# A change to a kernel

A Trainium2 kernel in raw Bass. Each change is traced through the code before it is run; then its result is given, and at the end why.

## The inputs

From the reference program:

~~~python
D_MODEL = 1024
BATCH = 1
SEQ = 256
DEPTH = 1
MIX = D_MODEL // 2
GM_CHUNK = 128
GM_GROUPS = 4
GM_GW = MIX // GM_GROUPS
CONV_WIDTH = 4
LRU_BLOCKS = 8
LRU_BW = MIX // LRU_BLOCKS
LRU_C = 8.0
N_HEADS = 8
HEAD_DIM = MIX // N_HEADS
N_KV = 2
HPG = N_HEADS // N_KV
CMP_LEN = 32
CMP_STRIDE = 16
SLC_LEN = 64
SLC_TOPN = 8
WIN = 512
Q_BLOCK = 128
NSA_Q = N_HEADS * HEAD_DIM
NSA_KV = N_KV * HEAD_DIM
POOL_WINDOWS = (2, 4, 8, 16)
POOL_GROUPS = len(POOL_WINDOWS)
POOL_GW = MIX // POOL_GROUPS
N_BRANCH = 4
N_GROUPS = 4
EXPERTS_PER_GROUP = 4
N_EXPERTS = N_GROUPS * EXPERTS_PER_GROUP
EXPERT_TOPK = 2
D_EXPERT = D_MODEL // 2
EPS = 1e-6
NEG_INF = -1e30
FORCE_SCORE = 1e6
IN_SPLITS = (MIX, MIX, MIX, MIX, NSA_Q, 6 * NSA_KV, 3 * N_HEADS, MIX, N_BRANCH * D_MODEL)
N_IN = sum(IN_SPLITS)
_gather_bg = jax.vmap(jax.vmap(_gather_blocks))
DEPTH_2 = 2
CHUNK = 64
HEAD_DIM_2 = 64
NORM_EPS = 1e-6
D_RWKV = D_MODEL // 2
N_RWKV_HEADS = D_RWKV // HEAD_DIM_2
D_CONV = D_MODEL // 2
def setup_inputs(seed=0):
    out = dict(first_inputs(seed))
    for name, value in second_inputs(seed + 1).items():
        if name != "x":
            out[name + "_2"] = value
    return out
def setup_inputs(seed=0):
    import zlib
    import numpy as np
    out = dict(_drawn_inputs(seed))
    spreads = {}
    factors = {'gm_norm_g': 8.0,
     'gm_b': 2.703,
     'lru_ba': 8.0,
     'lru_bx': 8.0,
     'cmp_pe': 8.0,
     'pool_scale': 2.914,
     'router_b_expert': 4.842,
     'a_lnx_g_2': 4.844,
     'a_lnx_b_2': 3.607,
     'b_ln_g_2': 3.477,
     'b_ln_b_2': 3.665,
     'c_q_norm_g_2': 7.591,
     'c_k_norm_g_2': 8.0,
     'router_b_group': 8.0}
    for name, (base, spread) in spreads.items():
        noise = np.random.default_rng([zlib.crc32(name.encode()), seed]).standard_normal(out[name].shape)
        drawn = base * np.exp(spread * noise) if base else spread * noise
        out[name] = jnp.asarray(drawn.astype(out[name].dtype))
    for name, factor in factors.items():
        out[name] = (out[name] * factor).astype(out[name].dtype)
    return out
~~~

## The kernel

This version passes the check below. Parts that the changes do not touch are left out, as marked.

~~~python
import numpy as np
import concourse.bass as bass
from concourse import mybir
from contextlib import ExitStack
FP32 = mybir.dt.float32
BF16 = mybir.dt.bfloat16
F32R = mybir.dt.float32r
ACT = mybir.ActivationFunctionType
ALU = mybir.AluOpType
AX = mybir.AxisListType
P = 128
D = 1024
T = 256
KD = D // P
# ... lines 15 to 17 left out
UNIT = 2048
# ... lines 19 to 21 left out
RING = 6
# ... lines 23 to 25 left out
N_HEADS, N_TYPES = 8, 3
N_CMP = 15
N_FOX = 16
# ... lines 29 to 108 left out
def pack(parts, given):
    out = np.zeros((P, sum(w for _, w in parts)), np.float32)
    table, _ = offsets(parts)
# ... lines 112 to 122 left out
def lay_out(a):
# ... lines 124 to 160 left out
    two = lambda v: np.concatenate([v, v]).reshape(P, 1)
# ... lines 162 to 173 left out
def build(nc, x_t, stream, small_1, cmp_w1, small_2, consts, out):
    n_units = stream.shape[0]
    assert n_units % RING == 0
    with ExitStack() as ctx:
# ... lines 178 to 180 left out
        def S(name):
            if name not in sems:
                sems[name] = ctx.enter_context(nc.semaphore("s_" + name))
            return sems[name]
        ring = sb("ring", [P, RING, UNIT])
# ... lines 186 to 188 left out
        X = sb("X", [P, KD, T])
        H = sb("H", [P, KD, T])
        SQ = sb("SQ", [P, KD, T])
        rstd = sb("rstd", [P, T])
# ... lines 193 to 203 left out
        bank = [ctx.enter_context(nc.psum_tensor(f"bank{n}", [P, 512], FP32)) for n in range(8)]
        def C(name, *dims):
            a, w = OFF_C[name]
            return con[:, a:a + w]
# ... lines 208 to 213 left out
        def tiles(ap, n):
            return ap.rearrange("p (m t) -> p m t", m=n)
# ... lines 216 to 223 left out
        cut = Carve(arena, ARENA)
# ... lines 225 to 228 left out
        mg = tiles(cut(4 * KD * T), 4 * KD)
        after_mg = cut.at
# ... lines 231 to 237 stand in the diff
        cw1_flat = cut(2 * 32 * HD)
# ... lines 239 to 245 stand in the diff
        late = arena[:, after_mg - 16 * T:after_mg]
# ... lines 247 to 249 left out
        v_c = cut(2 * HD)
# ... lines 251 to 260 stand in the diff
        gsum, rt_w2 = route[:, 56:64], route[:, 286:288]
        cut = Carve(arena, ARENA)
        kkt, qt, kh, bh = (tiles(cut(MT * T), MT) for _ in range(4))
        bon, gup = (tiles(cut(MT * T), MT) for _ in range(2))
        glu = tiles(cut(MT * 288), MT)
        cacc, ctmp = (tiles(cut(MT * T), MT) for _ in range(2))
# ... lines 267 to 271 left out
        cut = Carve(arena, ARENA, phase)
# ... lines 273 to 283 left out
        cut = Carve(arena, ARENA)
        fq = tiles(cut(2 * KD * T), 2 * KD)
        f_sq, f_rs = (tiles(cut(2 * 2 * T), 2) for _ in range(2))
        f_v = tiles(cut(TT * D), TT)
# ... lines 288 to 294 stand in the diff
            return tiny[:, at:at + width]
# ... lines 296 to 303 left out
        GROUPS = (["u0", "u1", "v0", "v1", "ga0", "ga1", "re0", "re1", "q0", "q1", "kvc", "ks", "vs", "kw", "vw",
                   "g24", "xd0", "xd1"] + [f"mg{n}" for n in range(16)])
        GI = {name: n for n, name in enumerate(GROUPS)}
        PARTS = ["ks", "kw", "g24"]
        FULL, unit = {}, 0
# ... lines 309 to 322 left out
        N_SLOTS = N_HEADS * N_TYPES
# ... lines 324 to 330 left out
        for name in GI:
            if FULL[name][0] in ("ab", "c"):
                FULL[name] = ("unit_used", D_UNITS[FULL[name][0]] + FULL[name][1])
        STEP0, SPLIT0 = {"moe": 0}, {"moe": 0}
        for n in range(4):
            STEP0[f"ffn{n}"] = MOE_STEPS + n * FFN_STEPS
# ... lines 337 to 345 stand in the diff
        def split_order(name, steps, eng, split, use):
            def trip(used, first, static, i=None, half=None):
                split(first, static, i)
                use(used, static % 2, half)
# ... lines 350 to 359 left out
            use(steps - 1, (steps - 1) % 2)
# ... lines 361 to 370 stand in the diff
            sp.dma_start(X[:, :, :], x_t.rearrange("(k p) t -> p k t", p=P)).then_inc(S("x"), 16)
            def load(s, unit):
                sp.dma_start(ring[:, s, :], unit.rearrange("a p n -> (a p) n")).then_inc(S(f"unit{s}"), 16)
# ... lines 374 to 380 left out
            with sp.Fori(0, n_units // RING - 1) as i:
                for s in range(RING):
                    sp.wait_ge(S("unit_used"), i * RING + s + 1)
                    load(s, stream[bass.ds(i * RING + (RING + s), 1), :, :])
            sp.wait_ge(S("out"), 1)
            sp.dma_start(out.rearrange("(k p) t -> p k t", p=P), X[:, :, :]).then_inc(S("stored"), 16)
            sp.wait_ge(S("stored"), 16)
        @block.gpsimd
        def _(pool):
            chain = [0]
            def link(ins):
                chain[0] += 1
                ins.then_inc(S("pool_chain"), 1)
                pool.wait_ge(S("pool_chain"), chain[0])
# ... lines 395 to 399 left out
            pool.wait_ge(S("proj_free"), GI["xd1"] + 1)
            link(pool.tensor_tensor(win_a[:, :, 1:16 + T], xd[:, :, 1:16 + T], xd[:, :, 0:15 + T], ALU.add))
            src, dst = win_a, win_b
            for m, w in enumerate(WINDOWS):
                if m < MT - 1:
                    link(pool.tensor_tensor(dst[:, m + 1:, w:16 + T], src[:, m + 1:, w:16 + T],
                                            src[:, m + 1:, 0:16 + T - w], ALU.add))
                first = C("pool_n").rearrange("p (m t) -> p m t", m=4)[:, m, :]
                link(pool.tensor_tensor(first_cols[:, m, :], src[:, m, 16:32], first, ALU.mult))
                link(pool.tensor_scalar(src[:, m, 16:16 + T], src[:, m, 16:16 + T], 1.0 / w, None, ALU.mult))
                link(pool.tensor_copy(src[:, m, 16:32], first_cols[:, m, :]))
# ... lines 411 to 417 stand in the diff
                b = h % 2
# ... lines 419 to 421 left out
                m = C("mask3")
# ... lines 423 to 426 left out
        def _(act):
            chain = [0]
            def link(ins):
                chain[0] += 1
# ... lines 431 to 437 stand in the diff
                src = bank[5 + n % 2][:, 0:dst.free_size()]
                if len(dst.shape) == 3:
                    src = tiles(src, dst.shape[1])
                act.activation(dst, src, func, scale=scale).then_inc(S("proj_free"), 1)
            def root_mean(name, scale=1.0 / D, eps=0, width=T):
# ... lines 443 to 468 left out
            act.wait_ge(S("proj_free"), GI["v1"] + 1)
            for t in range(TT):
                link(act.activation(tiles(v_junk, 2)[:, t, :], v1[:, t, :], ACT.Square, accum_out=v_ss[:, t:t + 1]))
            act.wait_ge(S("con"), 16)
            act.activation(v_rstd, v_ss, ACT.Sqrt, bias=C("eps")[:, 0:1], scale=1.0 / MIX).then_inc(S("v_sums"), 1)
# ... lines 474 to 487 stand in the diff
                act.wait_ge(S("pt_full"), n + 1)
                if n >= 2:
# ... lines 490 to 496 stand in the diff
                if j == 1:
                    act.wait_ge(S("side_full"), SI["hid"] + 1)
                    act.activation(hid_c[:, :, 0:N_CMP], tiles(bank[7][:, 0:32], 2)[:, :, 0:N_CMP], gelu).then_inc(S("side_free"), 1)
                if j == 2:
                    act.wait_ge(S("lam_abs"), 1)
                    act.activation(lam_z, lam_t, ACT.Exp, scale=-1.0).then_inc(S("lam_z"), 1)
                    act.wait_ge(S("lam_u"), 1)
                    act.activation(lam_l, lam_t, ACT.Ln).then_inc(S("lam_l"), 1)
                if j in (7, 8, 9, 10):
                    name, dst, bias = (("wa0", th_r, hb_a), ("wa1", th_r, hb_a), ("wx0", th_i, hb_x),
                                       ("wx1", th_i, hb_x))[j - 7]
                    act.wait_ge(S("side_full"), SI[name] + 1)
                    for t in range(2):
                        m = 2 * (j % 2 == 0) + t
                        ins = act.activation(dst[:, m, :], bank[7][:, t * T:(t + 1) * T], ACT.Tanh,
                                             bias=bias[:, m:m + 1], scale=0.5)
                    ins.then_inc(S("side_free"), 1)
                if j in (11, 12):
                    name = f"po{j - 11}"
                    act.wait_ge(S("side_full"), SI[name] + 1)
                    for t in range(2):
                        m = 2 * (j - 11) + t
                        ins = act.activation(yd[:, m, :], bank[7][:, t * T:(t + 1) * T], ACT.Copy,
                                             scale=P1("pool_s")[:, m:m + 1])
                    ins.then_inc(S("side_free"), 1)
                if j == 13:
                    act.wait_ge(S("log_a"), 1)
                    act.activation(th_i[:, :, :], th_r[:, :, :], ACT.Tanh).then_inc(S("tanh_l"), 1)
                    act.activation(th_r[:, :, :], th_r[:, :, :], ACT.Exp).then_inc(S("decay"), 1)
                if j == 15:
                    act.wait_ge(S("e_ok"), 1)
                    act.activation(e_b[:, :, :], e_b[:, :, :], ACT.Sqrt).then_inc(S("e_root"), 1)
# ... lines 529 to 536 stand in the diff
                lap = 16 * (unit // RING + 1)
                act.wait_ge(S(f"unit{unit % RING}"), lap if i is None else i * 16 + lap)
                act.wait_ge(S("unit_used"), n + (D_UNITS[name] - SPLIT + 1))
                act.activation(w_hi[:, unit % SPLIT, :], ring[:, unit % RING, :], ACT.Copy).then_inc(S("w_hi"), 1)
# ... lines 541 to 543 left out
            def h_rounded(n):
                for k in range(KD):
                    act.wait_ge(S("normed"), n * KD + k + 1)
                    act.activation(h_hi[:, k, :], H[:, k, :], ACT.Copy).then_inc(S("h_hi"), 1)
# ... lines 548 to 554 left out
            act.activation(gsum, gsum, ACT.Exp).then_inc(S("rt_e"), 1)
            act.wait_ge(S("rt_2"), 1)
            act.activation(rt_w2, rt_w2, ACT.Exp).then_inc(S("rt_e"), 1)
            def silu_steps(name, steps):
                u0 = D_UNITS[name]
                def use(s, parity, half=None):
                    act.wait_ge(S("unit_used"), u0 + 2 if isinstance(s, int) and s == 0 else s * 3 + (u0 + 1))
                    act.activation(sil[parity], tiles(bank[4 + 2 * parity][:, :], 2), ACT.Silu)\
                       .then_inc(S("silu_done"), 1)
                split_order(name, steps, act, lambda n, static, i=None: split(name, n, static, i), use)
            silu_steps("moe", MOE_STEPS)
            act.wait_ge(S("out_1"), 1)
# ... lines 567 to 583 stand in the diff
                h_rounded(3 + (first - 3) // 2)
                silu_steps(f"ffn{n}", FFN_STEPS)
# ... lines 586 to 596 left out
            act.activation(pp[0:HD, 12, :], pp[0:HD, 12, :], ACT.Tanh).then_inc(S("lora_in"), 1)
            act.activation(pp[:, 13, :], pp[:, 13, :], ACT.Tanh, scale=0.5).then_inc(S("lora_in"), 1)
# ... lines 599 to 602 left out
            for m in range(MT):
                act.activation(lw[:, m, :], bank[m // 2][:, (m % 2) * T:(m % 2 + 1) * T], ACT.Tanh,
                               bias=hd_base[:, m:m + 1], scale=0.5).then_inc(S("lora_out"), 1)
            for m in range(MT):
                act.activation(rate[:, m, :], bank[2 + m // 2][:, (m % 2) * T:(m % 2 + 1) * T], ACT.Tanh,
                               bias=hi_base[:, m:m + 1], scale=0.5).then_inc(S("lora_out"), 1)
            for n in range(2, 6):
                evac(f"ab{n}", pr[:, 2 * n:2 * n + 2, 1:1 + T], ACT.Copy)
            for n in range(2):
                act.wait_ge(S("side_full"), SI[f"gu{n}"] + 1)
                act.activation(gup[:, 2 * n:2 * n + 2, :], tiles(bank[7][:, :], 2), ACT.Copy).then_inc(S("side_free"), 1)
# ... lines 614 to 618 left out
            act.activation(e_p[:, :, :], e_p[:, :, :], ACT.Exp).then_inc(S("exps"), 1)
            act.activation(e_n[:, :, :], cum_l[:, :, :], ACT.Exp, scale=-1.0).then_inc(S("exps"), 1)
            act.wait_ge(S("kk_used"), 1)
            act.activation(e_l[:, :, :], cum_l[:, :, :], ACT.Exp).then_inc(S("exps"), 1)
# ... lines 623 to 645 left out
            act.activation(e_mean, bank[7][:, 0:T], ACT.Copy, scale=1.0 / MIX).then_inc(S("side_free"), 1)
            act.wait_ge(S("ln_centered"), 1)
            act.activation(ctmp[:, :, :], cacc[:, :, :], ACT.Square).then_inc(S("ln_sq"), 1)
            root_mean("ln2", scale=1.0 / MIX, eps=2)
            act.wait_ge(S("ln_scaled"), 1)
            for m in range(MT):
                act.activation(H[:, MT + m, :], cacc[:, m, :], ACT.Silu, bias=P2("ln_b")[:, m:m + 1],
                               scale=P2("ln_g")[:, m:m + 1]).then_inc(S("y_conv"), 1)
            act.wait_ge(S("unit_used"), D_UNITS["ab_out"] + 1)
# ... lines 655 to 665 left out
            for n in range(8):
                act.wait_ge(S(FULL[f"c{n}"][0]), FULL[f"c{n}"][1])
                if n >= 2:
                    act.wait_ge(S("side_full"), SI[f"hs{n - 2}"] + 1)
                act.activation(f_sq[:, n % 2, :], bank[5 + GI[f"c{n}"] % 2][:, :], ACT.Square).then_inc(S("f_sq"), 1)
# ... lines 671 to 677 left out
            act.activation(fe[0:N_FOX, :], fa[0:N_FOX, :], ACT.Exp, scale=-1.0).then_inc(S("f_exp"), 1)
            act.wait_ge(S("f_one"), 1)
            act.activation(fl[0:N_FOX, :], fa[0:N_FOX, :], ACT.Ln).then_inc(S("f_log"), 1)
            for n in range(8):
                act.wait_ge(S("side_full"), SI[f"cb{n}"] + 1)
                act.activation(f_cum[:, 2 * n:2 * n + 2, :], tiles(bank[7][:, :], 2), ACT.Copy).then_inc(S("side_free"), 1)
            def fox_slot(n):
# ... lines 685 to 703 stand in the diff
            ffn(3, 13)
        @block.vector
        def _(dve):
            chain = [0]
            def link(ins):
                chain[0] += 1
                ins.then_inc(S("dve_chain"), 1)
                dve.wait_ge(S("dve_chain"), chain[0])
            def h_left(nth):
                for half in range(2):
                    ks = slice(4 * half, 4 * half + 4)
                    dve.wait_ge(S("h_hi"), nth * KD + 4 * half + 4)
# ... lines 716 to 725 left out
            def norm(n, side, gain, dst):
                dve.wait_ge(S("side_free"), SI[side] + 1)
                link(dve.reciprocal(rstd[:, :], rstd[:, :]))
                for k in range(KD):
                    dve.scalar_tensor_tensor(dst[:, k, :], X[:, k, :], gain[:, k:k + 1], rstd[:, :], ALU.mult,
                                             ALU.mult).then_inc(S("normed"), 1)
# ... lines 732 to 742 left out
            dve.wait_ge(S("proj_free"), GI["kvc"] + 1)
# ... lines 744 to 796 left out
            def soft_2(n):
                b, h, kind = n % 2, n // 3, n % 3
                dve.wait_ge(S("exp_done"), 2 * (n + 1))
                inv = inv_sum[:, 2 * b:2 * b + 2]
                link(dve.reciprocal(inv, row_sum[:, 2 * b:2 * b + 2]))
                link(dve.tensor_tensor(inv, inv, gates3[:, :, 3 * h + kind], ALU.mult))
                for t in range(TT):
                    i = inv[:, t:t + 1]
                    if kind == 0:
                        w = p_cmp[:, t * P:t * P + N_CMP]
# ... lines 807 to 813 stand in the diff
                link(dve.tensor_scalar(xc[:, m, :], rec[:, m, 0:T], w[:, m:m + 1], P1("conv_b")[:, m:m + 1],
# ... lines 815 to 848 left out
            def recur_3():
                dve.wait_ge(S("e_root"), 1)
                link(dve.scalar_tensor_tensor(xc[:, :, :], e_b[:, :, :], 0.5, xc[:, :, :], ALU.mult, ALU.mult))
                for m in range(MT):
# ... lines 853 to 859 stand in the diff
                    compressed()
                    lam_1()
                if j == 3:
                    lam_2()
                if 3 <= j <= 6:
                    conv(j - 3)
                if j == 12:
                    recur_1()
                if j == 14:
                    recur_2()
                if j == 15:
                    recur_3()
            def run_slot(n):
                if n < N_SLOTS:
# ... lines 874 to 881 stand in the diff
            for n in range(4):
                for half in range(2):
                    unit = 2 * n + half
                    dve.wait_ge(S("unit_used"), D_UNITS["branch"] + unit + 1)
                    for b in range(2):
                        d0 = 4 * half + 2 * b
                        dst = SQ if n == 0 else H
# ... lines 889 to 894 left out
            dve.tensor_scalar(H[:, :, :], SQ[:, :, :], 0.5, None, ALU.mult).then_inc(S("merged"), 1)
            def add_square(name, dst, src=None):
                for n in range(SQUARE):
                    dve.wait_ge(S("unit_used"), D_UNITS[name] + n + 1)
# ... lines 899 to 962 left out
            def hid_steps(name, steps, experts=False):
                s0 = STEP0[name]
                def use(s, parity, half=None):
                    dve.wait_ge(S("silu_done"), s + (s0 + 1))
                    up = tiles(bank[5 + 2 * parity][:, :], 2)
                    dve.tensor_tensor(hid, sil[parity], up, ALU.mult).then_inc(S("hid_32"), 1)
# ... lines 969 to 982 left out
            dve.wait_ge(S("unit_used"), D_UNITS["moe"] + 3 * MOE_STEPS)
# ... lines 984 to 987 left out
            norm(2, "norm2", P1("nf"), X)
            def add_normed(n, gain_index, half):
                gain = P2("n")[:, gain_index * KD:(gain_index + 1) * KD]
                if half:
                    link(dve.tensor_scalar(half_gain, gain, 0.5, None, ALU.mult))
# ... lines 993 to 1004 stand in the diff
                pre_norm(first, 6 * layer + place)
# ... lines 1006 to 1010 left out
            dve.wait_ge(S("normed"), 3 * KD)
# ... lines 1012 to 1015 left out
            def shift(n):
                dve.wait_ge(S("proj_free"), GI[f"ab{n}"] + 1)
                two = slice(2 * n, 2 * n + 2)
# ... lines 1019 to 1084 left out
            def conv_taps(count):
                for k in range(taps_done[0], min(taps_done[0] + count, CONV_B)):
                    for m in range(MT):
                        w = P2("conv_w")[:, MT * k + m:MT * k + m + 1]
                        src = glu[:, m, k:k + T]
# ... lines 1090 to 1177 left out
            def head_norm(n):
                dve.wait_ge(S("side_free"), SI[f"hs{n}"] + 1)
                link(dve.reciprocal(f_rs[:, n % 2, :], f_rs[:, n % 2, :]))
                gain = qg8 if n < 4 else P2("kg")
# ... lines 1182 to 1207 left out
            def fox_slot(n):
                if n < N_FOX:
# ... lines 1210 to 1214 left out
                    dve.tensor_tensor(fat_s[:, b, :], bank[b][:, 0:384], f_mc[:, b, :], ALU.add).then_inc(S("fsc_free"), 1)
# ... lines 1216 to 1220 left out
                if 1 <= n <= N_FOX:
                    b = (n - 1) % 2
                    dve.wait_ge(S("fexp_done"), 2 * n)
# ... lines 1224 to 1240 stand in the diff
            dve.tensor_copy(half_gain, half_gain).then_inc(S("out"), 1)
        @block.tensor
        def _(pe):
            def unit_ready(n, count=None):
                pe.wait_ge(S(f"unit{n % RING}"), 16 * (n // RING + 1) if count is None else count)
                return ring[:, n % RING, :].rearrange("p (k n) -> p k n", k=KD)
            def side_begin(name):
                if SI[name]:
                    pe.wait_ge(S("side_free"), SI[name])
# ... lines 1250 to 1257 stand in the diff
                n = GI[name]
                if n >= 2:
                    pe.wait_ge(S("proj_free"), n - 1)
                return bank[5 + n % 2]
            def project(ps, weights, src=H):
                for k in range(KD):
                    ins = pe.matmul(ps, weights(k), src[:, k, :], start=(k == 0), stop=(k == KD - 1))
                return ins
            def project_tokens(ps, weights, width):
                for t in range(TT):
                    for k in range(KD):
# ... lines 1269 to 1278 stand in the diff
            for name in ("u0", "u1", "v0", "v1", "ga0", "ga1", "re0", "re1", "q0", "q1", "kvc"):
                ps, w = group_begin(name), unit_ready(FULL[name][1] - 1)
                if name[0] == "v":
                    project_tokens(ps, lambda k: w[:, k, :], UC).then_inc(S("unit_used"), 1)
                else:
                    unit_channels(ps, w)
            for k_name, v_name in (("ks", "vs"), ("kw", "vw")):
# ... lines 1286 to 1292 left out
                project_tokens(ps, lambda k: w[:, k, P:2 * P], P).then_inc(S("unit_used"), 1)
            pe.wait_ge(S("sm1"), 16)
            w_gate = P1("w_gate").rearrange("p (k n) -> p k n", k=KD)
            project_tokens(group_begin("g24"), lambda k: w_gate[:, k, :], 24).then_inc(S("part_full"), 1)
# ... lines 1297 to 1332 left out
            def pairs(name, w, src, ready, count):
                ps = side_begin(name)
                pe.wait_ge(S(ready), count)
                for t in range(2):
# ... lines 1337 to 1343 stand in the diff
                    compress_hidden()
                if j == 3:
                    compress_out()
                if j in (7, 8):
                    pairs(f"wa{j - 7}", wa, xc, "xc", MT)
                if j in (9, 10):
# ... lines 1350 to 1356 stand in the diff
                ps = bank[n % 2]
# ... lines 1358 to 1369 left out
            def turn(n):
                pe.wait_ge(S("p_ok"), n + 1)
# ... lines 1372 to 1378 stand in the diff
            def values(n):
# ... lines 1380 to 1387 stand in the diff
                    ins = pe.matmul(o, v_c[:, g * HD:(g + 1) * HD], w[:, 0:T], start=True, stop=False)
                else:
                    v = vn[:, kind - 1, :].rearrange("p (t d) -> p t d", t=TT)[:, :, g * HD:(g + 1) * HD]
                    pe.matmul(o, v[:, 0, :], w[:, 0:T], start=False, stop=False)
                    ins = pe.matmul(o[:, P:T], v[:, 1, :], w[:, T:T + P], start=False, stop=(kind == 2))
                ins.then_inc(S("pv_done"), 1)
# ... lines 1394 to 1403 stand in the diff
                pe.wait_ge(S(ready[n][0]), ready[n][1])
                if n == 3:
                    pe.wait_ge(S("side_free"), SI["po1"] + 1)
                src = y
                for half in range(2):
# ... lines 1409 to 1418 left out
                    ins.then_inc(S("unit_used"), 1)
            def square(name, src, ready, count):
                pe.wait_ge(S(ready), count)
                for n in range(SQUARE):
# ... lines 1423 to 1425 left out
                    ins.then_inc(S("unit_used"), 1)
# ... lines 1427 to 1429 left out
            pe.wait_ge(S("normed"), 2 * KD)
            w_route = P1("w_route").rearrange("p (k n) -> p k n", k=KD)
            project_tokens(bank[7], lambda k: w_route[:, k, :], 20).then_inc(S("side_full"), 1)
            def gated(name, steps, last_side, nth):
# ... lines 1434 to 1437 left out
                def halves(ps, w, x_hi, x_lo, terms, first, h_ready=False):
# ... lines 1439 to 1502 left out
            def pre_norm(n):
                norm_sums(n, f"n{n}")
                pe.wait_ge(S("normed"), (3 + (n - 3) // 2 + 1) * KD)
# ... lines 1506 to 1511 left out
            def ab_unit(n):
                unit_channels(group_begin(f"ab{n}"), unit_ready(FULL[f"ab{n}"][1] - 1))
# ... lines 1514 to 1520 stand in the diff
                for m in range(MT):
                    ins = pe.matmul(bank[2 * half + m // 2][:, (m % 2) * T:(m % 2 + 1) * T],
# ... lines 1523 to 1535 left out
            def head_sums(name, src, ready, count):
                ps = side_begin(name)
                pe.wait_ge(S(ready), count)
                pe.matmul(ps[:, :], C("head1"), src, start=True, stop=True).then_inc(S("side_full"), 1)
# ... lines 1540 to 1665 left out
            project(ps[0:N_FOX, 0:T], lambda k: w_f[:, k, :]).then_inc(S("side_full"), 1)
            for n in range(8, 12):
                ps, w = group_begin(f"c{n}"), unit_ready(FULL[f"c{n}"][1] - 1)
                project_tokens(ps, lambda k: w[:, k, :], UC).then_inc(S("unit_used"), 1)
            pe.wait_ge(S("f_cum"), 1)
            for n in range(8):
                ps = side_begin(f"cb{n}")
                for c in range(2):
                    h = 2 * n + c
                    pick = C("ident")[0:N_FOX, h:h + 1].to_broadcast([N_FOX, P])
                    ins = pe.matmul(ps[:, c * T:(c + 1) * T], pick, fc[0:N_FOX, :], start=True, stop=True)
# ... lines 1677 to 1683 stand in the diff
                    if n >= 2:
                        pe.wait_ge(S("fsc_free"), n - 1)
                    for t in range(TT):
# ... lines 1687 to 1712 stand in the diff
INPUTS = ["x_t", "stream", "small_1", "cmp_w1", "small_2", "consts"]
# ... lines 1714 to 1727 left out
~~~

## The check

Each version is built for the chip and then run in the instruction-level simulator with its race detector on. The run must end, and the outputs must be finite and agree with the reference within bounds. A version can fail by a data race, a semaphore race, a deadlock, NaN or inf, wrong values, a read of memory that it has not written, or a refusal by the build. The simulator fills memory that was never written with NaN and refuses most reads of bytes that still belong to an earlier tile.

## Change 1, to the kernel above

~~~diff
--- before.py
+++ after.py
@@ -231,7 +231,8 @@
         q1 = tiles(cut(MT * T), MT)
         xd = tiles(cut(MT * (16 + T)), MT)
         rec = tiles(cut(MT * 260), MT)
-        kvc = tiles(cut(2 * T), 2)
+        kvc_flat = cut(2 * T)
+        kvc = tiles(kvc_flat, 2)
         kd = tiles(cut(4 * T), 4)
         vn = tiles(cut(2 * TT * P), 2)
         v1 = tiles(cut(TT * MIX), TT)
@@ -239,7 +240,8 @@
         cw1 = cw1_flat.rearrange("p (c l e) -> p c l e", c=2, l=32)
         xc, th_r, th_i, e_b = (tiles(cw1_flat[:, n * 1024:(n + 1) * 1024], MT) for n in range(4))
         att_sp = cut(4 * 384)
-        att_s, att_p = tiles(att_sp[:, 0:768], 2), tiles(att_sp[:, 768:1536], 2)
+        att_s = tiles(att_sp[:, 0:768], 2)
+        att_p = [att_sp[:, 768:1152], att_sp[:, 1152:1536], kvc_flat[:, 0:384]]
         att_t = tiles(cut(2 * 384), 2)
         p_cmp = cut(2 * P)
         kpe = att_sp[:, 0:2 * 32 * 16].rearrange("p (c l n) -> p c l n", c=2, l=32)
@@ -251,10 +253,10 @@
         gates3 = tiles(cut(TT * 24), TT)
         v_junk = SQ[:, 4:8, :].rearrange("p k t -> p (k t)")
         first_cols = tiles(cut(4 * 16), 4)
-        junk = cut(T)
         cut = Carve(gated_32, GATED_32)
         sil = [tiles(cut(2 * T), 2) for _ in range(2)]
         hid = tiles(cut(2 * T), 2)
+        scratch = (sil[0], sil[1])
         comb_all = tiles(cut(N_EXP * T), N_EXP)
         route = cut(512)
         route_pick = tiles(route[:, 112:144], 2)
@@ -288,7 +290,8 @@
         f_gate = tiles(cut(KD * T), KD)
         f_cum = tiles(cut(N_FOX * T), N_FOX)
         f_mc = tiles(cut(2 * 384), 2)
-        fat_s, fat_p, fat_t = (tiles(cut(2 * 384), 2) for _ in range(3))
+        fat_s, fat_t = (tiles(cut(2 * 384), 2) for _ in range(2))
+        fat_p = tiles(cut(3 * 384), 3)
         f_o = tiles(cut(KD * T), KD)
         fz, fa, fe, fl, fc, fm = (cut(T) for _ in range(6))
         def small(at, width):
@@ -337,9 +340,9 @@
             SPLIT0[f"ffn{n}"] = 3 * STEP0[f"ffn{n}"]
         SQ0 = {"w_out": 0, "ab_out": SQUARE, "c_out": 2 * SQUARE}
         def fox_schedule(run_slot, run_gate):
-            for n in range(N_FOX + 2):
-                if n < 4:
-                    run_gate(n)
+            for n in range(N_FOX + 3):
+                if n < 8:
+                    run_gate(n // 2, n % 2)
                 run_slot(n)
         def up_count(name, s):
             return s * 3 + (D_UNITS[name] + 1)
@@ -361,10 +364,12 @@
             split(3 * steps - 1, 3 * steps - 1)
         def schedule(run_slot, run_mg):
             for j in range(16):
-                run_mg(j)
-                if j >= 3:
-                    for n in (2 * (j - 3), 2 * (j - 3) + 1):
-                        run_slot(n)
+                for half in range(2):
+                    run_mg(j, half)
+                    if j >= 3:
+                        run_slot(2 * (j - 3) + half)
+            for n in range(26, N_SLOTS + 3):
+                run_slot(n)
         block = ctx.enter_context(nc.Block())
         @block.sync
         def _(sp):
@@ -411,7 +416,7 @@
                 pool.tensor_tensor(xd[:, m, 16:16 + T], src[:, m, 16:16 + T], xd[:, m, 16:16 + T], ALU.subtract)\
                     .then_inc(S("pooled"), 1)
                 src, dst = dst, src
-            pool.wait_ge(S("added"), 1)
+            pool.wait_ge(S("added"), 4)
             link(pool.memset(pr[:, :, 0:1], 0.0))
             pool.memset(glu[:, :, 0:CONV_B - 1], 0.0).then_inc(S("zeroed_2"), 1)
             for h in range(N_FOX):
@@ -431,7 +436,9 @@
                 ins.then_inc(S("act_chain"), 1)
                 act.wait_ge(S("act_chain"), chain[0])
             def squares(n):
-                act.activation(SQ[:, :, :], X[:, :, :], ACT.Square).then_inc(S("squares"), 1)
+                for b in range(4):
+                    act.activation(SQ[:, 2 * b:2 * b + 2, :], X[:, 2 * b:2 * b + 2, :], ACT.Square)\
+                       .then_inc(S("squares"), 1)
             def evac(name, dst, func, scale=1.0):
                 n = GI[name]
                 act.wait_ge(S(FULL[name][0]), FULL[name][1])
@@ -474,14 +481,14 @@
             def exp(n):
                 act.wait_ge(S("max_ok"), n + 1)
                 b = n % 2
-                if n >= 2:
-                    act.wait_ge(S("pt_full"), n - 1)
+                if n >= 3:
+                    act.wait_ge(S("pt_full"), n - 2)
                 for t in range(TT):
                     if n % 3 == 0:
                         dst, src = p_cmp[:, t * P:t * P + N_CMP], att_s[:, b, t * 16:t * 16 + N_CMP]
                     else:
                         a, z = (0, P) if t == 0 else (P, 3 * P)
-                        dst, src = att_p[:, b, a:z], att_s[:, b, a:z]
+                        dst, src = att_p[n % 3][:, a:z], att_s[:, b, a:z]
                     act.activation(dst, src, ACT.Exp, bias=neg_max[:, 2 * b + t:2 * b + t + 1],
                                    accum_out=row_sum[:, 2 * b + t:2 * b + t + 1]).then_inc(S("exp_done"), 1)
             def weights_out(n):
@@ -490,7 +497,9 @@
                     act.wait_ge(S("pv_done"), n - 1)
                 w = 2 * P if n % 3 == 0 else 3 * P
                 act.activation(att_t[:, n % 2, 0:w], bank[2 + n % 2][:, 0:w], ACT.Copy).then_inc(S("pt_free"), 1)
-            def run_mg(j):
+            def run_mg(j, half):
+                if not half:
+                    return
                 if j == 8:
                     act.wait_ge(S("pooled"), MT)
                 evac(f"mg{j}", mg[:, 2 * j:2 * j + 2, :], ACT.Tanh, scale=0.5)
@@ -529,8 +538,8 @@
             def run_slot(n):
                 if n < N_SLOTS:
                     exp(n)
-                if 1 <= n <= N_SLOTS:
-                    weights_out(n - 1)
+                if 2 <= n < N_SLOTS + 2:
+                    weights_out(n - 2)
             schedule(run_slot, run_mg)
             def split(name, n, static, i=None):
                 unit = D_UNITS[name] + static
@@ -567,17 +576,19 @@
             squares(2)
             root_mean("norm2")
             def pre_norm(n):
-                if n > 3:
-                    act.wait_ge(S("added"), (n - 3) // 2)
-                else:
-                    act.wait_ge(S("normed"), 3 * KD)
-                squares(n)
+                for b in range(4):
+                    if n > 3:
+                        act.wait_ge(S("added"), 4 * ((n - 3) // 2 - 1) + b + 1)
+                    else:
+                        act.wait_ge(S("normed"), 2 * KD + 2 * b + 2)
+                    act.activation(SQ[:, 2 * b:2 * b + 2, :], X[:, 2 * b:2 * b + 2, :], ACT.Square)\
+                       .then_inc(S("squares"), 1)
                 root_mean(f"n{n}")
             def post_norm(n, full):
                 for b in range(4):
                     act.wait_ge(S("unit_used"), full[b])
-                    ins = act.activation(SQ[:, 2 * b:2 * b + 2, :], tiles(bank[b][:, :], 2), ACT.Square)
-                ins.then_inc(S("squares"), 1)
+                    act.activation(SQ[:, 2 * b:2 * b + 2, :], tiles(bank[b][:, :], 2), ACT.Square)\
+                       .then_inc(S("squares"), 1)
                 root_mean(f"n{n}")
             def ffn(n, first, follows=None):
                 pre_norm(first)
@@ -685,19 +696,20 @@
                 if n < N_FOX:
                     b = n % 2
                     act.wait_ge(S("fmax_ok"), n + 1)
-                    if n >= 2:
-                        act.wait_ge(S("fpt_full"), n - 1)
+                    if n >= 3:
+                        act.wait_ge(S("fpt_full"), n - 2)
                     for t, (a, z) in enumerate(((0, P), (P, 3 * P))):
-                        act.activation(fat_p[:, b, a:z], fat_s[:, b, a:z], ACT.Exp,
+                        act.activation(fat_p[:, n % 3, a:z], fat_s[:, b, a:z], ACT.Exp,
                                        bias=neg_max[:, 2 * b + t:2 * b + t + 1],
                                        accum_out=row_sum[:, 2 * b + t:2 * b + t + 1]).then_inc(S("fexp_done"), 1)
-                if 1 <= n <= N_FOX:
-                    act.wait_ge(S("fpt_full"), n)
-                    if n >= 3:
-                        act.wait_ge(S("fpv_done"), n - 2)
-                    act.activation(fat_t[:, (n - 1) % 2, :], bank[2 + (n - 1) % 2][:, 0:384], ACT.Copy)\
+                if 2 <= n < N_FOX + 2:
+                    act.wait_ge(S("fpt_full"), n - 1)
+                    if n >= 4:
+                        act.wait_ge(S("fpv_done"), n - 3)
+                    act.activation(fat_t[:, n % 2, :], bank[2 + n % 2][:, 0:384], ACT.Copy)\
                        .then_inc(S("fpt_free"), 1)
-            fox_schedule(fox_slot, lambda j: evac(f"c{12 + j}", f_gate[:, 2 * j:2 * j + 2, :], ACT.Tanh, scale=0.5))
+            fox_schedule(fox_slot, lambda j, half: half and evac(f"c{12 + j}", f_gate[:, 2 * j:2 * j + 2, :], ACT.Tanh,
+                                                                 scale=0.5))
             act.wait_ge(S("unit_used"), D_UNITS["ffn3"])
             split_first("ffn3")
             post_norm(12, squares_out("c_out"))
@@ -807,7 +819,7 @@
                         ins = dve.scalar_tensor_tensor(w, w, i, tiles(C("cmp_01"), 2)[:, t, 0:N_CMP], ALU.mult, ALU.mult)
                     else:
                         a, z = (0, P) if t == 0 else (P, 3 * P)
-                        ins = dve.tensor_scalar(att_p[:, b, a:z], att_p[:, b, a:z], i, None, ALU.mult)
+                        ins = dve.tensor_scalar(att_p[n % 3][:, a:z], att_p[n % 3][:, a:z], i, None, ALU.mult)
                 ins.then_inc(S("p_ok"), 1)
             def conv(m):
                 w = P1("conv_w")
@@ -853,7 +865,9 @@
                     ins = dve.tensor_tensor_scan(e_b[:, m, :], th_r[:, m, :], xc[:, m, :], 0.0, ALU.mult, ALU.add)
                 link(ins)
                 dve.tensor_tensor(gate[:, :, :], gate[:, :, :], e_b[:, :, :], ALU.mult).then_inc(S("y_b"), 1)
-            def run_mg(j):
+            def run_mg(j, half):
+                if not half:
+                    return
                 if j < 2:
                     gmlp(j)
                 if j == 2:
@@ -874,8 +888,8 @@
                     soft_1(n)
                 if 1 <= n <= N_SLOTS:
                     soft_2(n - 1)
-                if n >= 2 and (n - 2) % 6 == 5:
-                    p = (n - 2) // 6
+                if n >= 3 and (n - 3) % 6 == 5:
+                    p = (n - 3) // 6
                     dve.wait_ge(S("pv_done"), 6 * (p + 1))
                     dve.tensor_copy(yc[:, p, :], bank[4][:, (p % 2) * T:(p % 2) * T + T]).then_inc(S("o_free"), 1)
             schedule(run_slot, run_mg)
@@ -993,12 +1007,16 @@
                     gain = half_gain
                 dve.wait_ge(S("side_free"), SI[f"n{n}"] + 1)
                 link(dve.reciprocal(rstd[:, :], rstd[:, :]))
-                for k in range(KD):
-                    ins = dve.scalar_tensor_tensor(SQ[:, k, :], bank[k // 2][:, (k % 2) * T:(k % 2 + 1) * T],
-                                                   gain[:, k:k + 1], rstd[:, :], ALU.mult, ALU.mult)
-                link(ins)
-                dve.tensor_tensor(X[:, :, :], X[:, :, :], SQ[:, :, :], ALU.add).then_inc(S("added"), 1)
-                dve.wait_ge(S("added"), (n - 2) // 2)
+                for b in range(4):
+                    two = scratch[b % 2]
+                    for c in range(2):
+                        k = 2 * b + c
+                        ins = dve.scalar_tensor_tensor(two[:, c, :], bank[b][:, c * T:(c + 1) * T], gain[:, k:k + 1],
+                                                       rstd[:, :], ALU.mult, ALU.mult)
+                    link(ins)
+                    dve.tensor_tensor(X[:, 2 * b:2 * b + 2, :], X[:, 2 * b:2 * b + 2, :], two, ALU.add)\
+                       .then_inc(S("added"), 1)
+                dve.wait_ge(S("added"), 4 * ((n - 2) // 2))
             def pre_norm(n, gain_index):
                 norm(n, f"n{n}", P2("n")[:, gain_index * KD:(gain_index + 1) * KD], H)
             def ffn(n, first, layer, place, follows=None):
@@ -1224,17 +1242,18 @@
                     inv = inv_sum[:, 2 * b:2 * b + 2]
                     link(dve.reciprocal(inv, row_sum[:, 2 * b:2 * b + 2]))
                     link(dve.tensor_scalar(inv, inv, 0.5, None, ALU.mult))
+                    p3 = fat_p[:, (n - 1) % 3, :]
                     for t, (a, z) in enumerate(((0, P), (P, 3 * P))):
-                        ins = dve.tensor_scalar(fat_p[:, b, a:z], fat_p[:, b, a:z], inv[:, t:t + 1], None, ALU.mult)
+                        ins = dve.tensor_scalar(p3[:, a:z], p3[:, a:z], inv[:, t:t + 1], None, ALU.mult)
                     ins.then_inc(S("fp_ok"), 1)
-                if n >= 3 and n % 2 == 1:
-                    p = (n - 3) // 2
+                if n >= 4 and n % 2 == 0:
+                    p = (n - 4) // 2
                     dve.wait_ge(S("fpv_done"), 2 * (p + 1))
                     if p == 0:
                         dve.wait_ge(S("proj_free"), GI["c15"] + 1)
                     dve.scalar_tensor_tensor(f_o[:, p, :], f_gate[:, p, :], 1.0, bank[4][:, (p % 2) * T:(p % 2 + 1) * T],
                                              ALU.add, ALU.mult).then_inc(S("fo_free"), 1)
-            fox_schedule(fox_slot, lambda j: None)
+            fox_schedule(fox_slot, lambda j, half: None)
             split_first("ffn3")
             add_normed(12, 9, False)
             ffn(3, 13, 1, 4)
@@ -1250,8 +1269,9 @@
                 return bank[7]
             def norm_sums(n, name):
                 side_begin(name)
-                pe.wait_ge(S("squares"), n + 1)
                 for k in range(KD):
+                    if k % 2 == 0:
+                        pe.wait_ge(S("squares"), 4 * n + k // 2 + 1)
                     ins = pe.matmul(bank[7][:, 0:T], C("ones"), SQ[:, k, :], start=(k == 0), stop=(k == KD - 1))
                 ins.then_inc(S("side_full"), 1)
             def group_begin(name):
@@ -1269,10 +1289,17 @@
                         ins = pe.matmul(ps[:, t * width:(t + 1) * width], H[:, k, t * P:(t + 1) * P], weights(k),
                                         start=(k == 0), stop=(k == KD - 1))
                 return ins
-            def unit_channels(ps, w):
-                for c in range(2):
+            def unit_channels(ps, w, halves=(0, 1)):
+                for c in halves:
                     ins = project(ps[:, c * T:(c + 1) * T], lambda k: w[:, k, c * P:(c + 1) * P])
-                ins.then_inc(S("unit_used"), 1)
+                if c == 1:
+                    ins.then_inc(S("unit_used"), 1)
+            def half_unit(name, half):
+                n = FULL[name][1] - 1
+                if half == 0:
+                    unit_channels(group_begin(name), unit_ready(n), (0,))
+                else:
+                    unit_channels(bank[5 + GI[name] % 2], ring[:, n % RING, :].rearrange("p (k n) -> p k n", k=KD), (1,))
             pe.wait_ge(S("con"), 16)
             norm_sums(0, "norm0")
             pe.wait_ge(S("normed"), KD)
@@ -1337,7 +1364,10 @@
                     m = 2 * int(name[-1]) + t
                     ins = pe.matmul(ps[:, t * T:(t + 1) * T], w[:, m, :], src[:, m, :], start=True, stop=True)
                 ins.then_inc(S("side_full"), 1)
-            def run_mg(j):
+            def run_mg(j, half):
+                if half:
+                    half_unit(f"mg{j}", 1)
+                    return
                 if j in (1, 2):
                     gmlp(j - 1)
                 if j == 2:
@@ -1350,7 +1380,7 @@
                     pairs(f"wx{j - 9}", wx, xc, "xc", MT)
                 if j in (11, 12):
                     pairs(f"po{j - 11}", pool_w, xd[:, :, 16:16 + T], "pooled", MT)
-                unit_channels(group_begin(f"mg{j}"), unit_ready(FULL[f"mg{j}"][1] - 1))
+                half_unit(f"mg{j}", 0)
             def scores(n):
                 h, kind = n // 3, n % 3
                 hp, g = slice(HD * (h % 2), HD * (h % 2) + HD), h // 4
@@ -1372,7 +1402,7 @@
                 if n >= 2:
                     pe.wait_ge(S("pt_free"), n - 1)
                 ps = bank[2 + n % 2]
-                src = p_cmp if n % 3 == 0 else att_p[:, n % 2, :]
+                src = p_cmp if n % 3 == 0 else att_p[n % 3]
                 for b in range(2 if n % 3 == 0 else 3):
                     ins = pe.transpose(ps[:, b * P:(b + 1) * P], src[:, b * P:(b + 1) * P], C("ident"))
                 ins.then_inc(S("pt_full"), 1)
@@ -1380,8 +1410,8 @@
                 h, kind = n // 3, n % 3
                 g, pair = h // 4, h // 2
                 pe.wait_ge(S("pt_free"), n + 1)
-                if n % 6 == 0 and pair >= 2:
-                    pe.wait_ge(S("o_free"), pair - 1)
+                if n % 6 == 0 and pair >= 1:
+                    pe.wait_ge(S("o_free"), pair)
                 o = bank[4][HD * (h % 2):HD * (h % 2) + HD, (pair % 2) * T:(pair % 2) * T + T]
                 w = att_t[:, n % 2, :]
                 if kind == 0:
@@ -1394,10 +1424,10 @@
             def run_slot(n):
                 if n < N_SLOTS:
                     scores(n)
-                if 1 <= n <= N_SLOTS:
-                    turn(n - 1)
-                if n >= 2:
-                    values(n - 2)
+                if 2 <= n < N_SLOTS + 2:
+                    turn(n - 2)
+                if n >= 3:
+                    values(n - 3)
             schedule(run_slot, run_mg)
             ready = {0: ("zeroed", 1), 1: ("y_b", 1), 2: ("o_free", MT), 3: ("side_free", SI["po1"] + 1)}
             for n, y in ((0, u), (1, gate), (2, yc), (3, yd)):
@@ -1514,7 +1544,7 @@
             for n in (6, 0, 1):
                 ab_unit(n)
             pe.wait_ge(S("sm2"), 16)
-            pe.wait_ge(S("added"), 1)
+            pe.wait_ge(S("added"), 4)
             pe.wait_ge(S("lora_in"), 1)
             for half in range(2):
                 h = slice(HD * half, HD * half + HD)
@@ -1677,7 +1707,7 @@
                 ins.then_inc(S("side_full"), 1)
             pe.wait_ge(S("hn_done"), 8)
             pe.wait_ge(S("proj_free"), GI["c11"] + 1)
-            pe.wait_ge(S("added"), 4)
+            pe.wait_ge(S("added"), 16)
             def fox_slot(n):
                 if n < N_FOX:
                     h = slice(HD * (n % 2), HD * (n % 2) + HD)
@@ -1687,26 +1717,26 @@
                         ins = pe.matmul(bank[n % 2][:, P * t:P * t + P + P * t], fq[h, n // 2, t * P:(t + 1) * P],
                                         fq[h, KD + n // 2, 0:P * (t + 1)], start=True, stop=True)
                     ins.then_inc(S("fsc_full"), 1)
-                if 1 <= n <= N_FOX:
-                    b = (n - 1) % 2
-                    pe.wait_ge(S("fp_ok"), n)
-                    if n >= 3:
-                        pe.wait_ge(S("fpt_free"), n - 2)
+                if 2 <= n < N_FOX + 2:
+                    b = n % 2
+                    pe.wait_ge(S("fp_ok"), n - 1)
+                    if n >= 4:
+                        pe.wait_ge(S("fpt_free"), n - 3)
                     for a in range(3):
-                        ins = pe.transpose(bank[2 + b][:, a * P:(a + 1) * P], fat_p[:, b, a * P:(a + 1) * P], C("ident"))
+                        ins = pe.transpose(bank[2 + b][:, a * P:(a + 1) * P], fat_p[:, (n - 2) % 3, a * P:(a + 1) * P],
+                                           C("ident"))
                     ins.then_inc(S("fpt_full"), 1)
-                if n >= 2:
-                    h, b = n - 2, n % 2
-                    pe.wait_ge(S("fpt_free"), n - 1)
+                if n >= 3:
+                    h, b = n - 3, (n - 3) % 2
+                    pe.wait_ge(S("fpt_free"), n - 2)
                     pair = h // 2
-                    if h % 2 == 0 and pair >= 2:
-                        pe.wait_ge(S("fo_free"), pair - 1)
+                    if h % 2 == 0 and pair >= 1:
+                        pe.wait_ge(S("fo_free"), pair)
                     o = bank[4][HD * (h % 2):HD * (h % 2) + HD, (pair % 2) * T:(pair % 2) * T + T]
                     pe.matmul(o, f_v[:, 0, h * HD:(h + 1) * HD], fat_t[:, b, 0:T], start=True, stop=False)
                     pe.matmul(o[:, P:T], f_v[:, 1, h * HD:(h + 1) * HD], fat_t[:, b, T:T + P], start=False, stop=True)\
                         .then_inc(S("fpv_done"), 1)
-            fox_schedule(fox_slot,
-                         lambda j: unit_channels(group_begin(f"c{12 + j}"), unit_ready(FULL[f"c{12 + j}"][1] - 1)))
+            fox_schedule(fox_slot, lambda j, half: half_unit(f"c{12 + j}", half))
             square("c_out", f_o, "fo_free", KD)
             norm_sums(12, "n12")
             ffn(3, 13)
~~~

### Trace

**Step 1. Hunks in order.**
- Buffers: `kvc_flat` is named. `att_p` becomes three 384-wide pieces, the third in `kvc_flat[:, 0:384]`. `junk` goes. `scratch` is `sil[0], sil[1]`. `fat_p` gets three buffers.
- `fox_schedule`: 19 slots, with gates as halves on slots 0..7. `schedule`: mg halves alternate with slots, plus a tail slot 26.
- `added` and `squares` now count 4 per norm, with waits rescaled on pool, ACT, DVE and PE.
- ACT: `exp` waits `pt_full` n-2, `weights_out(n - 2)`, evac on half 1. The fox slot shifts likewise.
- DVE: `att_p[n % 3]`, the `yc` copy one slot later, `add_normed` per bank through `scratch`, `f_o` at even n >= 4.
- PE: `norm_sums` waits per pair, `half_unit`, `turn(n - 2)`, `values(n - 3)`, tighter `o_free`/`fo_free` waits. The fox slot shifts likewise.

**Step 2. `att_p` reuse.** Kind 0 uses `p_cmp`, kind 1 uses `att_p[1]`, kind 2 uses `att_p[2]`, so each buffer returns after three slots. Does `exp(n)` overwrite before the transpose has read? It waits `pt_full` >= n-2, meaning transposes 0..n-3 are done, and n-3 is the previous user. For n=5 it waits 3, so turn(2) is done. The size, 384 of `kvc_flat`'s 512, fits. `exp(2)` is the first write there. It follows `max_ok` 3, hence scores(2), which PE issues after `compress_hidden()` at j=2. The Trainium skill's TensorE page says matmuls complete in program order, so PE's reads in `compress_hidden()` are behind it. Any `kvc` reader is in left-out lines.

**Step 3. Two-deep state under the weaker wait.** `row_sum` is indexed by n%2. Can `exp(n)` overwrite sums that `soft_2(n-2)` still reads? DVE runs `soft_2(n-2)` in slot n-1, with its reciprocal linked, before `soft_1(n)` gives `max_ok` n+1. `neg_max` and `att_s` are rewritten by `soft_1(n)` after `soft_2(n-2)` waited `exp_done` 2(n-1). Both are ordered.

**Step 4. Attention pipeline progress.** In slot n PE runs scores(n), turn(n-2), values(n-3).
- turn(n-2) needs `p_ok` n-1, which DVE gives in slot n-1.
- values(n-3) needs `pt_free` n-2, which ACT gives in slot n-1.
- ACT's `weights_out(n-2)` needs `pt_full` n-1 from PE slot n, and `pv_done` n-3 from PE slot n-1.
- At a pair change, values(6) in PE slot 9 waits `o_free` 1, which DVE gives in slot 8 after `pv_done` 6 from PE slot 8.
- At the end, slot 26 runs values(23), and DVE has (26-3)%6 = 5, so p=3 is copied.

No cycle appears.

**Step 5. mg halves.** PE runs half 0, slot 2(j-3), half 1, and the next slot. `unit_used` rises only with c == 1, so the ring slot stays held between the halves. ACT evacuates at half 1, after its own even slot, which depends on PE only up to that same slot. DVE's j-body also moved to half 1. At j=3 DVE runs slot 0 before `lam_2()`, and `soft_1(0)` needs only scores(0), which PE issues before half 1. PE at j=7 half 0 waits `xc` MT. `conv(3)` ran at DVE j=6 half 1, after DVE slot 6, which PE has already served. This holds.

**Step 6. Norm counts.** `squares` gives 4 per norm, and `norm_sums(n)` waits 4n+1 .. 4n+4. `pre_norm(3)` waits `normed` 18, 20, 22, 24, matching X pairs written in place by `norm(2, ...)`. `pre_norm(5)` waits `added` 1..4. `root_mean` rewrites `rstd` only after PE's sums over all four pairs, so DVE has finished with `rstd` by then. The PE waits of 4 and 16 match the old 1 and 4.

**Step 7. `scratch`.** Bank b=0 goes through `sil[0]`, b=1 through `sil[1]`, and b=2 uses `sil[0]` again. `link(ins)` for b=1 comes after the b=0 add on the FIFO VectorE queue, so that read has ended. The next ACT Silu into `sil` follows a matmul of `H` from the next norm, which DVE issues later. The multiply has one PSUM tensor input (`bank[b]`) and SBUF `rstd`, which is legal.

**Step 8. Fox schedule: where do the gates fall?** `if n < 8: run_gate(n // 2, n % 2)` puts c12 on n=0,1, c13 on n=2,3, c14 on n=4,5, and c15 on n=6,7. ACT evacuates only where half is 1, so c15's `proj_free` increment comes at ACT n=7, after ACT's `fox_slot(6)`. PE completes c15's unit at PE n=7, after PE's `fox_slot(6)`.

**Step 9. Who needs c15 earlier?** DVE at n=4, p=0, runs:
`dve.wait_ge(S("fpv_done"), 2 * (p + 1))`
`if p == 0: dve.wait_ge(S("proj_free"), GI["c15"] + 1)`.
Before the change this sat at n=3, with c15 issued by PE and ACT at n=3 ahead of their slots. Can PE and ACT now reach n=7 while DVE stands in slot 4?
- `fpv_done` 2 is met: PE slot 4 runs values for head 1.
- By then DVE has given `fp_ok` at n=1..4, so 4 in all.
- PE slot 5: `pe.wait_ge(S("fp_ok"), n - 1)` is 4, met.
- PE n=6: c15 half 0 is issued. `fsc_free` n-1 = 5 is met, since DVE slot 4 adds its scores before this point. Then `fp_ok` >= 5 is required. The fifth increment is in DVE slot 5, behind the blocked wait.
- So PE never reaches n=7, c15 half 1 is never issued and its `unit_used` is never given.
- ACT slot 5 waits `fmax_ok` 6. The increment is in left-out lines, but slot 5's `fat_s`, which its exponent reads, is written by DVE in slot 5. Even an ACT running ahead would meet `evac("c15")`, waiting for PE's unit.

Could another increment fill `proj_free`? It is counted in `evac` in group order, and c15's own evacuation is needed for `GI["c15"] + 1`. No printed line gives an extra one. The cycle is closed: DVE slot 4 waits for ACT's evac of c15, that waits for PE n=7, PE n=7 stands behind PE slot 6, and PE slot 6 waits for DVE slot 5.

**Step 10. Remaining fox places.** `fat_p[:, n % 3]` with `fpt_full` >= n-2 matches step 2. `fat_t[:, n % 2]` waits `fpv_done` n-3, which covers head n-4. `fo_free` >= pair matches DVE's even-slot copies, and the last is n=18, p=7. Without the c15 wait these would progress.

**Step 11. Weighing.** The earlier phases show no printed fault. Removing `junk` could matter only if a left-out line names it, and no printed line does. The fox cycle does not depend on timing: the wait for all four gates stayed at p == 0 while the gates were spread over eight slots. The forecast is a hang in the fox attention, with DVE in slot 4, PE in slot 6 and ACT not past its slot 5.

Verdict before the run: it deadlocks (chance of passing: 3 in 100).

### Result

The version deadlocked.

~~~text
DeadlockException: Deadlock detected!
simulate(): machine quiescent with 16 timeline(s) still parked — deadlock:
  Core 0: DVE waits for ACT, ACT waits for DVE.
  The program has branches, so an instruction said to be still to come may never run.
  Core 0: DVE is stuck at I-3453 (TensorScalarPtr, kernel.py:1254): s_proj_free (Sem116) is 60 and must be >= 61. ACT I-1318 (Activation, kernel.py:448) would add 1, but comes 10 instructions after I-1304, where ACT is stuck.
  Core 0: ACT is stuck at I-1304 (EventSemaphore, just before kernel.py:702): s_fmax_ok (Sem183) is 5 and must be >= 6. DVE I-3462 (TensorScalarPtr, kernel.py:1237) would add 1, but comes 5 instructions after I-3453, where DVE is stuck; 10 more instructions would add to it.
  Core 0: PE is stuck at I-8671 (Matmult, kernel.py:1736): s_fo_free (Sem224) is 0 and must be >= 1. DVE I-3453 (TensorScalarPtr, kernel.py:1254) would add 1, but DVE is stuck at it; 7 more instructions would add to it.
  Core 0: PL is stuck at I-219 (TensorTensor, kernel.py:428): s_fsc_fr
~~~

## Trying a fix

Step 9 found it: DVE's slot 4 needs `s_proj_free` 61, has 60; c15 is missing. ACT holds in slot 5 on `s_fmax_ok` 5 of 6. PE stops earlier than traced, at slot 5's `s_fo_free` 0 of 1. Each `f_o` pair should await only its own gate unit.

~~~diff
--- before.py
+++ after.py
@@ -1250,6 +1250,6 @@
                     p = (n - 4) // 2
                     dve.wait_ge(S("fpv_done"), 2 * (p + 1))
-                    if p == 0:
-                        dve.wait_ge(S("proj_free"), GI["c15"] + 1)
+                    if p % 2 == 0:
+                        dve.wait_ge(S("proj_free"), GI[f"c{12 + p // 2}"] + 1)
                     dve.scalar_tensor_tensor(f_o[:, p, :], f_gate[:, p, :], 1.0, bank[4][:, (p % 2) * T:(p % 2 + 1) * T],
                                              ALU.add, ALU.mult).then_inc(S("fo_free"), 1)
~~~

Pairs 0, 2, 4 and 6 are formed in DVE slots 4, 8, 12 and 16, while ACT evacuates c12 to c15 at 1, 3, 5 and 7, before its own slots. Each unit fills `f_gate` rows 2j and 2j+1, so odd pairs are covered. Later `proj_free` increments follow the counted ones on ACT. No buffer grows. The remaining risk is a fault that the hang hid in the slots after 4 or in the last norms. Chance of passing: 91 in 100.

The patched version passed the check.

The run confirms the patch, simulator only; nothing was run on a chip. It cures the fault: in slots 4, 8, 12 and 16 DVE waits for the unit that wrote the `f_gate` rows it reads, and `p + 1` is in the same unit. The three further waits add only order the data needs. No overlap or part of the change is given up, and no other printed wait shows the slip.

## Why change 1 failed

The rule comes from the code: an engine may not wait for an increment whose producer needs that engine's later work. Before the change PE and ACT issued each whole gate unit at n = 0 to 3, ahead of that slot's attention work, and DVE first waited at n=3. One wait for the last unit was therefore safe. Semaphore waits in such a cycle would hang a chip as well; that was not run.

The trace in hindsight. The forecast of a hang in the fox attention was right. Steps 8 and 9 decided it: c15's evacuation at ACT n=7 against DVE's wait in slot 4.

Step 9 is false in "PE n=6: c15 half 0 is issued" and in "PE slot 6 waits for DVE slot 5". It passed over `fo_free`, on which PE already stops in slot 5, at head 2 of pair 1. Step 11 repeats the slip with "PE in slot 6". The ACT position that it gives, not past slot 5, agrees with the message.

Step 9 left the `fmax_ok` increment to left-out lines, and the message confirms that DVE gives it later. Step 2's `kvc` readers and step 11's `junk` also rested on left-out lines. The patched version keeps both edits and passes.

To carry over. When issued work is spread over more pipeline slots, recompute for every wait on any piece of it the slot in which each engine now produces that piece. Compare that with how far those engines can run while the waiter stands still.
